# A change to a kernel

A Trainium2 kernel in Tile. Each change is traced through the code before it is run; then its result is given, and at the end why.

## The inputs

From the reference program:

~~~python
D_MODEL = 1024
BATCH = 1
SEQ = 256
DEPTH = 1
PLE_DIM = 256
SGU_CHUNK = 128
SGU_GROUPS = 8
SGU_WIDTH = D_MODEL
SGU_GROUP_DIM = SGU_WIDTH // SGU_GROUPS
ATT_HEADS = 16
HEAD_DIM = 64
ATT_WIDTH = ATT_HEADS * HEAD_DIM
MOBA_BLOCK = 256
MOBA_TOPK = 3
Q_CHUNK = 64
REL_BUCKETS = 32
REL_MAX_DIST = 1024
D_FF = 4 * D_MODEL
EPS = 1e-6
SPLITS = (SGU_WIDTH, SGU_WIDTH, ATT_WIDTH, ATT_WIDTH, ATT_WIDTH, D_MODEL, D_MODEL)
IN_COLS = sum(SPLITS)
_gather_blocks = jax.vmap(jax.vmap(lambda blocks, idx: blocks[idx]))
SSD_HEAD_DIM = 64
D_SSD = D_MODEL
SSD_HEADS = D_SSD // SSD_HEAD_DIM
SSD_GROUPS = 2
SSD_STATE = 128
CONV_K = 4
SSD_CHUNK = 128
CONV_CH = D_SSD + 2 * SSD_GROUPS * SSD_STATE
ATTN_HEAD_DIM = 64
D_ATTN = D_MODEL
ATTN_Q_HEADS = D_ATTN // ATTN_HEAD_DIM
ATTN_KV_HEADS = 2
Q_PER_KV = ATTN_Q_HEADS // ATTN_KV_HEADS
D_KV = ATTN_KV_HEADS * ATTN_HEAD_DIM
WINDOW = 128
ATTN_SCALE = ATTN_HEAD_DIM ** -0.5
D_MIX = D_SSD + D_ATTN
MOE_GROUPS = 8
TOP_K = 2
def setup_inputs(seed=0):
    out = dict(first_inputs(seed))
    for name, value in second_inputs(seed + 1).items():
        if name != "x":
            out[name + "_2"] = value
    return out
def setup_inputs(seed=0):
    import zlib
    import numpy as np
    out = dict(_drawn_inputs(seed))
    spreads = {}
    factors = {'ln_v_g': 3.988,
     'ln_v_b': 6.666,
     'norm_ple_g': 5.083,
     'conv_b_2': 2.727,
     'd_skip_2': 6.491,
     'ssd_norm_2': 3.778,
     'attn_sinks_2': 5.111,
     'attn_norm_2': 2.793,
     'norm_ffn_2': 4.178,
     'norm_final_2': 2.818}
    for name, (base, spread) in spreads.items():
        noise = np.random.default_rng([zlib.crc32(name.encode()), seed]).standard_normal(out[name].shape)
        drawn = base * np.exp(spread * noise) if base else spread * noise
        out[name] = __import__('jax').numpy.asarray(drawn.astype(out[name].dtype))
    for name, factor in factors.items():
        out[name] = (out[name] * factor).astype(out[name].dtype)
    return out
~~~

## The kernel

This version passes the check below.

~~~python
from contextlib import ExitStack
import concourse.bass as bass
import concourse.tile as tile
from concourse import mybir
from concourse._compat import with_exitstack
from concourse.masks import make_identity
F32 = mybir.dt.float32
F32R = mybir.dt.float32r
I32 = mybir.dt.int32
AF = mybir.ActivationFunctionType
OP = mybir.AluOpType
AX = mybir.AxisListType
PSUM = bass.MemoryType.PSUM
DRAM = bass.MemoryType.DRAM
P = 128
S = 256
NT = 2
D = 1024
KD = D // P
EPS = 1e-6
NEG = -1e30
H = 16
HD = 64
BUCKETS = 32
BIASW = 384
@with_exitstack
def mega(ctx, tc, a, out, dbg=None):
    nc = tc.nc
    a = {n: (v[0] if v.shape[0] == 1 and len(v.shape) > 1 else v) for n, v in a.items()}
    dbg = dbg or {}
    def dump(name, t):
        if name in dbg:
            nc.gpsimd.dma_start(dbg[name], t)
    def pool(stack, name, bufs=1, **kw):
        return stack.enter_context(tc.tile_pool(name=name, bufs=bufs, **kw))
    cst = pool(ctx, "cst")
    rawp = pool(ctx, "rawp", bufs=4)
    wp = pool(ctx, "wp", bufs=6)
    act = pool(ctx, "act")
    gp = pool(ctx, "gp", bufs=2)
    tt = pool(ctx, "tt")
    sm = pool(ctx, "sm", bufs=4)
    drp = pool(ctx, "drp", space=DRAM)
    acc = pool(ctx, "acc", bufs=5, space=PSUM)
    mm = pool(ctx, "mm", bufs=3, space=PSUM)
    def row(ap, n, name, p=gp, tag="g"):
        t = p.tile([P, n], F32, tag=tag, name=name)
        nc.gpsimd.dma_start(t, bass.AP(tensor=ap.tensor, offset=ap.offset, ap=[[0, P], [1, n]]))
        return t
    xres = act.tile([P, NT, D], F32, name="xres")
    for t in range(NT):
        nc.sync.dma_start(xres[:, t, :], a["x"][t * P:(t + 1) * P, :])
    g_mix = row(a["norm_mix_g"], D, "g_mix")
    ident = cst.tile([P, P], F32, name="ident")
    make_identity(nc, ident)
    negh = cst.tile([P, 1], F32, name="negh")
    nc.gpsimd.memset(negh, -0.5)
    ones = cst.tile([P, P], F32, name="ones")
    nc.gpsimd.memset(ones, 1.0)
    tri = cst.tile([P, P], F32, name="tri")
    nc.gpsimd.affine_select(tri, ones, [[1, P]], OP.is_ge, 0.0, base=0, channel_multiplier=-1)
    gtm = cst.tile([P, P], F32, name="gtm")
    nc.gpsimd.affine_select(gtm, ones, [[-1, P]], OP.is_gt, 0.0, base=0, channel_multiplier=1)
    ltm = cst.tile([P, P], F32, name="ltm")
    nc.gpsimd.affine_select(ltm, ones, [[1, P]], OP.is_gt, 0.0, base=0, channel_multiplier=-1)
    raws = [rawp]
    def load(ap, shape):
        raw = raws[0].tile([P] + shape, F32, tag="raw", name="raw")
        raws.append(raws.pop(0))
        nc.sync.dma_start(raw, ap)
        return raw
    def split(raw, shape, buf=None):
        hi, lo = buf or [wp.tile([P] + shape, F32R, tag="w" + x, name="w" + x) for x in ("hi", "lo")]
        nc.scalar.copy(hi, raw)
        nc.vector.tensor_tensor(lo, raw, hi.bitcast(F32), op=OP.subtract)
        return hi, lo
    def mm3(ps, l, r, lsel, rsel, first, last):
        nc.tensor.matmul(ps, l[0][lsel], r[0][rsel], start=first, stop=False)
        nc.tensor.matmul(ps, l[0][lsel], r[1][rsel], start=False, stop=False)
        nc.tensor.matmul(ps, l[1][lsel], r[0][rsel], start=False, stop=last)
    def rms(src, dst, gain, n=D, inplace=False):
        ss = sm.tile([P, 1], F32, tag="ss", name="ss")
        sq = gp.tile([P, D], F32, tag="xn", name="sq") if inplace else dst
        nc.scalar.activation(sq, src, AF.Square, accum_out=ss)
        nc.vector.tensor_scalar(ss, ss, 1.0 / n, EPS, op0=OP.mult, op1=OP.add)
        rs = sm.tile([P, 1], F32, tag="rs", name="rs")
        nc.gpsimd.tensor_tensor(rs, ss, negh, op=OP.pow)
        nc.vector.scalar_tensor_tensor(dst, src, rs, gain, op0=OP.mult, op1=OP.mult)
    def split_ps(hi, lo, ps, scale=None):
        if scale is None:
            nc.scalar.copy(hi, ps)
            nc.vector.tensor_tensor(lo, ps, hi.bitcast(F32), op=OP.subtract)
        else:
            nc.scalar.mul(hi, ps, scale)
            nc.vector.scalar_tensor_tensor(lo, ps, scale, hi.bitcast(F32), op0=OP.mult, op1=OP.subtract)
    def to_t(src, hl, t, k0=0, n=KD, pp=(mm, "mm"), scale=None):
        for q in range(0, n, 4):
            w = min(4, n - q)
            ps = pp[0].tile([P, 4, P], F32, tag=pp[1], name="tps")
            for i in range(w):
                nc.tensor.transpose(ps[:, i, :], src[:, (q + i) * P:(q + i + 1) * P], ident)
            sl = (slice(None), slice(k0 + q, k0 + q + w), slice(t * P, (t + 1) * P))
            split_ps(hl[0][sl], hl[1][sl], ps[:, :w, :], scale)
    def hl_tile(p, shape, name):
        return (p.tile(shape, F32R, name=name + "hi", tag=name + "hi"),
                p.tile(shape, F32R, name=name + "lo", tag=name + "lo"))
    ts = lambda t: slice(t * P, (t + 1) * P)
    al = slice(None)
    def block_a(hT, w, n0s, evac, spare=(), hook=lambda: None):
        v = w.rearrange("(k p) n -> p k n", p=P)
        ps, ws = [], []
        for n0 in n0s:
            for c in range(2):
                raw = load(v[:, 4 * c:4 * c + 4, n0:n0 + 512], [4, 512])
                for i in range(2):
                    buf = None if len(ws) < 6 else [x[:, len(ws) - 6] for x in spare]
                    ws.append(split(raw[:, 2 * i:2 * i + 2, :], [2, 512], buf))
        for t in range(NT):
            for n, n0 in enumerate(n0s):
                ps = mm.tile([P, 512], F32, tag="mm", name="pa")
                for k in range(KD):
                    mm3(ps, hT, ws[4 * n + k // 2], (al, k, ts(t)), (al, k % 2, al), k == 0, k == KD - 1)
                evac(n, t, ps)
                hook()
            if t == 0:
                now()
    def block_b(hT, ap, evac):
        raw = load(ap, [KD, 2 * P])
        ps = mm.tile([P, 2, S], F32, tag="mm", name="pb")
        for j in range(2):
            wt = split(raw[:, :, j * P:(j + 1) * P], [KD, P])
            for k in range(KD):
                mm3(ps[:, j, :], wt, hT, (al, k, al), (al, k, al), k == 0, k == KD - 1)
        evac(ps)
    def rows_of(w, order=None):
        v = w.rearrange("(k p) n -> p k n", p=P)
        raw = None
        for kk in order or range(w.shape[0] // P):
            if kk % 2 == 0:
                raw = load(v[:, kk:kk + 2, :], [2, D])
            yield split(raw[:, kk % 2, :], [D])
    def accs(p=None, tag="acc"):
        p = p or acc
        return [[p.tile([P, 512], F32, tag=tag, name="po") for _ in range(2)] for _ in range(NT)]
    def row_mm(ps, l, wt, k, t, first, last):
        for n in range(2):
            mm3(ps[t][n], l, wt, (al, k, ts(t)), (al, slice(n * 512, n * 512 + 512)), first, last)
    def out_proj(hTs, w, done, late=4, ps=None, order=None):
        order = order or list(range(w.shape[0] // P))
        ps = ps or accs()
        held = []
        mm_ = lambda kk, wt, t: row_mm(ps, hTs[kk // KD], wt, kk % KD, t, kk == order[0], kk == order[-1])
        for i, wt in enumerate(rows_of(w, order)):
            if i >= len(order) - late:
                held.append((order[i], wt))
                continue
            for t in range(NT):
                mm_(order[i], wt, t)
            yield
        for t in range(NT):
            for kk, wt in held:
                mm_(kk, wt, t)
            done(t, ps[t])
    def wide(name):
        return tuple(tt.tile([P, KD, S], F32R, tag=name + x, name=name + x) for x in ("hi", "lo"))
    hT = wide("hT")
    def normed(t, gain):
        xn = gp.tile([P, D], F32, tag="xn", name="xn")
        rms(xres[:, t, :], xn, gain)
        return xn
    def add_res(t, ps):
        for n in range(2):
            sl = slice(n * 512, (n + 1) * 512)
            nc.vector.tensor_tensor(xres[:, t, sl], xres[:, t, sl], ps[n], op=OP.add)
    xn0, xn1 = (normed(t, g_mix) for t in range(NT))
    to_t(xn0, hT, 0)
    later = [lambda: to_t(xn1, hT, 1, pp=(acc, "acc"))]
    def now():
        for f in later:
            f()
        later.clear()
    b1 = ExitStack()
    bp = pool(b1, "bp")
    tp = pool(b1, "tp", bufs=2)
    qT = bp.tile([P, H // 2, S], F32, name="qT")
    kT = bp.tile([P, H // 2, S], F32, name="kT")
    vat = tt.tile([P, NT, D], F32, tag="atTlo", name="vat")
    w_in = a["w_in"]
    w_in_v = w_in.rearrange("(k p) n -> p k n", p=P)
    vs = bp.tile([P, NT, D], F32, name="vs")
    us = bp.tile([P, NT, D], F32, name="us")
    for dst, n0 in ((vs, 1024), (us, 0)):
        for i in range(2):
            block_a(hT, w_in, [n0 + i * 512],
                    lambda n, t, ps: nc.scalar.activation(dst[:, t, i * 512:(i + 1) * 512], ps, AF.Gelu_apprx_tanh))
    rbt = bp.tile([64, H], F32, name="rbt")
    nc.vector.memset(rbt[32:64, :], NEG)
    nc.gpsimd.dma_start(rbt[0:BUCKETS, :], a["rel_bias"])
    hot = tp.tile([BUCKETS + 1, BIASW], F32, tag="s", name="hot")
    nc.gpsimd.dma_start(hot, a["hot"])
    pbias = acc.tile([P, 512], F32, tag="acc", name="pbias")
    nc.tensor.matmul(pbias[:H, :BIASW], rbt[:BUCKETS + 1, :], hot, start=True, stop=True)
    brow = tp.tile([H, BIASW], F32, tag="pT", name="brow")
    nc.vector.tensor_copy(brow, pbias[:H, :BIASW])
    bdr = drp.tile([H, P, BIASW - 1], F32, name="bdr")
    nc.gpsimd.dma_start(bdr, brow[:, None, :BIASW - 1].to_broadcast([H, P, BIASW - 1]))
    W = bp.tile([P, H, S], F32, name="W")
    nc.gpsimd.dma_start(W, bass.AP(tensor=bdr.tensor, offset=bdr.offset + P - 1,
                                   ap=[[BIASW - 2, P], [P * (BIASW - 1), H], [1, S]]))
    wsg = gp.tile([P, 8, P], F32, tag="xn", name="wsg")
    nc.scalar.dma_start(wsg, a["w_sgu_spatial"].rearrange("g t s -> t g s"))
    wsT = bp.tile([P, 8, P], F32, name="wsT")
    for q in range(2):
        ps = acc.tile([P, 4, P], F32, tag="acc", name="wps")
        for i in range(4):
            nc.tensor.transpose(ps[:, i, :], wsg[:, 4 * q + i, :], ident)
        nc.vector.tensor_tensor(wsT[:, 4 * q:4 * q + 4, :], ps, tri[:, None, :].to_broadcast([P, 4, P]), op=OP.mult)
    bsr = tp.tile([8, P], F32, tag="sg", name="bsr")
    nc.gpsimd.dma_start(bsr, a["b_sgu_spatial"])
    ps = acc.tile([P, 512], F32, tag="acc", name="bps")
    nc.tensor.transpose(ps[:, :8], bsr, ident[:8, :8])
    bsg = bp.tile([P, 8], F32, name="bsg")
    nc.vector.tensor_copy(bsg, ps[:, :8])
    g_ln = row(a["ln_v_g"], D, "g_ln")
    b_ln = row(a["ln_v_b"], D, "b_ln")
    for t in range(NT):
        st = sm.tile([P, 2, 6], F32, tag="st", name="st")
        for i in range(2):
            nc.vector.bn_stats(st[:, i, :], vs[:, t, i * 512:(i + 1) * 512])
        mv = sm.tile([P, 2], F32, tag="mv", name="mv")
        nc.vector.bn_aggr(mv, st)
        ve = sm.tile([P, 1], F32, tag="ss", name="ve")
        nc.vector.tensor_scalar(ve, mv[:, 1:2], EPS, None, op0=OP.add)
        rs = sm.tile([P, 1], F32, tag="rs", name="rs")
        nc.gpsimd.tensor_tensor(rs, ve, negh, op=OP.pow)
        nc.vector.tensor_scalar(vs[:, t, :], vs[:, t, :], mv[:, 0:1], rs, op0=OP.subtract, op1=OP.mult)
        nc.vector.tensor_tensor(vs[:, t, :], vs[:, t, :], g_ln, op=OP.mult)
        nc.vector.tensor_tensor(vs[:, t, :], vs[:, t, :], b_ln, op=OP.add)
        for q in range(2):
            ps = acc.tile([P, 4, P], F32, tag="acc", name="sps")
            for i in range(4):
                g = 4 * q + i
                nc.tensor.matmul(ps[:, i, :], wsT[:, g, :], vs[:, t, g * P:(g + 1) * P], start=True, stop=True)
            for i in range(4):
                g = 4 * q + i
                nc.vector.scalar_tensor_tensor(us[:, t, g * P:(g + 1) * P], ps[:, i, :], bsg[:, g:g + 1],
                                               us[:, t, g * P:(g + 1) * P], op0=OP.add, op1=OP.mult)
    dump("ya", us)
    for i in range(2):
        block_a(hT, w_in, [4096 + i * 512],
                lambda n, t, ps: nc.vector.tensor_copy(vat[:, t, i * 512:(i + 1) * 512], ps))
    for dst, n0 in ((qT, 2048), (kT, 3072)):
        for i in range(4):
            block_b(hT, w_in_v[:, :, n0 + i * 256:n0 + (i + 1) * 256],
                    lambda ps: nc.vector.tensor_copy(dst[:, 2 * i:2 * i + 2, :], ps))
    yb = tt.tile([P, NT, D], F32, tag="atThi", name="yb")
    lsum = bp.tile([P, NT, H], F32, name="lsum")
    dump("qT", qT)
    dump("W", W)
    def attention():
        for t in range(NT):
            kn = P * (t + 1)
            for half in range(2):
                pav = acc.tile([P, 8, HD], F32, tag="acc", name="pav")
                for jq in range(2):
                    psc = [acc.tile([P, 2, S], F32, tag="acc", name="psc") for _ in range(2)]
                    for jj in range(2):
                        j = half * 4 + jq * 2 + jj
                        for i in range(2):
                            r = slice(i * HD, (i + 1) * HD)
                            nc.tensor.matmul(psc[i][:, jj, :kn], qT[r, j, ts(t)], kT[r, j, :kn], start=True, stop=True)
                    for i in range(2):
                        h0 = half * 8 + jq * 4 + i
                        s = tp.tile([P, 2, S], F32, name="s")
                        c0 = P * (1 - t)
                        nc.vector.scalar_tensor_tensor(s[:, :, :kn], psc[i][:, :, :kn], HD ** -0.5,
                                                       W[:, h0:h0 + 3:2, c0:c0 + kn], op0=OP.mult, op1=OP.add)
                        nm = sm.tile([P, 2], F32, tag="nm", name="nm")
                        nc.vector.tensor_reduce(nm, s[:, :, :kn], AX.X, OP.max, negate=True)
                        for jj in range(2):
                            h = h0 + 2 * jj
                            nc.scalar.activation(s[:, jj, :kn], s[:, jj, :kn], AF.Exp, bias=nm[:, jj:jj + 1],
                                                 accum_out=lsum[:, t, h:h + 1])
                        pt = acc.tile([P, 4, P], F32, tag="acc", name="pt")
                        for jj in range(2):
                            for kt in range(t + 1):
                                nc.tensor.transpose(pt[:, jj * (t + 1) + kt, :], s[:, jj, ts(kt)], ident)
                        pT = tp.tile([P, 4, P], F32, name="pT")
                        nc.scalar.copy(pT[:, :2 * (t + 1), :], pt[:, :2 * (t + 1), :])
                        for jj in range(2):
                            h = h0 + 2 * jj
                            for kt in range(t + 1):
                                nc.tensor.matmul(pav[:, h - half * 8, :], pT[:, jj * (t + 1) + kt, :],
                                                 vat[:, kt, h * HD:(h + 1) * HD], start=kt == 0, stop=kt == t)
                    yield
                hs = slice(half * 8, half * 8 + 8)
                ri = sm.tile([P, 8], F32, tag="ri", name="ri")
                nc.vector.reciprocal(ri, lsum[:, t, hs])
                nc.vector.tensor_tensor(yb[:, t, half * 512:(half + 1) * 512].rearrange("p (h d) -> p h d", d=HD),
                                        pav, ri[:, :, None].to_broadcast([P, 8, HD]), op=OP.mult)
    units = attention()
    step = lambda: next(units, None)
    sgb = bp.tile([P, NT, D], F32, tag="vs", name="sgb")
    for i in range(2):
        def gate_a(n, t, ps):
            sl = slice(i * 512, (i + 1) * 512)
            sg = tp.tile([P, 512], F32, name="sg")
            nc.scalar.activation(sg, ps, AF.Tanh, scale=0.5)
            nc.vector.scalar_tensor_tensor(us[:, t, sl], sg, 1.0, us[:, t, sl], op0=OP.add, op1=OP.mult)
        block_a(hT, w_in, [5120 + i * 512], gate_a, hook=step)
    for i in range(2):
        block_a(hT, w_in, [6144 + i * 512],
                lambda n, t, ps: nc.scalar.activation(sgb[:, t, i * 512:(i + 1) * 512], ps, AF.Tanh, scale=0.5), hook=step)
    for _ in units:
        pass
    dump("yb", yb)
    dump("merged", us)
    for t in range(NT):
        nc.vector.scalar_tensor_tensor(yb[:, t, :], sgb[:, t, :], 1.0, yb[:, t, :], op0=OP.add, op1=OP.mult)
        nc.vector.tensor_tensor(us[:, t, :], us[:, t, :], yb[:, t, :], op=OP.add)
        to_t(us[:, t, :], hT, t, scale=0.5)
    b1.close()
    b2 = ExitStack()
    fp = pool(b2, "fp", bufs=2)
    prj = fp.tile([P, NT, D], F32, name="prj", bufs=1)
    g_ffn = row(a["norm_ffn_g"], D, "g_ffn")
    def add_norm(gain):
        def done(t, ps):
            add_res(t, ps)
            xn = normed(t, gain)
            if t == 0:
                to_t(xn, hT, t)
            else:
                later.append(lambda: to_t(xn, hT, t, pp=(acc, "acc")))
        return done
    for _ in out_proj([hT], a["w_out"], add_norm(g_ffn)):
        pass
    pin = fp.tile([P, NT, 256], F32, name="pin", bufs=1)
    nc.scalar.dma_start(pin, a["p"][0].rearrange("(t q) d -> q t d", q=P))
    pTs = (fp.tile([P, 2, S], F32R, name="pThi", bufs=1), fp.tile([P, 2, S], F32R, name="pTlo", bufs=1))
    for t in range(NT):
        to_t(pin[:, t, :], pTs, t, n=2)
    wpp = list(rows_of(a["w_ple_proj"]))
    for t in range(NT):
        for n in range(2):
            sl = slice(n * 512, (n + 1) * 512)
            ps = mm.tile([P, 512], F32, tag="mm", name="ppj")
            for k in range(2):
                mm3(ps, pTs, wpp[k], (al, k, ts(t)), (al, sl), k == 0, k == 1)
            nc.vector.tensor_copy(prj[:, t, sl], ps)
    now()
    dump("x1", xres)
    w1v = a["w_ff1"].rearrange("(k p) n -> p k n", p=P)
    NB = 16
    acts = {}
    ff2_rows = rows_of(a["w_ff2"])
    def ff1(b):
        hl = hl_tile(fp, [P, 2, S], "ah")
        def evac(ps):
            r = fp.tile([P, 2, S], F32, name="r")
            nc.scalar.activation(r, ps, AF.Relu)
            nc.vector.tensor_tensor(r, r, r, op=OP.mult)
            split_ps(hl[0], hl[1], r)
        block_b(hT, w1v[:, :, b * 256:(b + 1) * 256], evac)
        acts[b] = hl
    g_ple = row(a["norm_ple_g"], D, "g_ple")
    po = accs()
    ff1(0)
    held = []
    for b in range(NB):
        if b + 1 < NB:
            ff1(b + 1)
        for k in range(2):
            wt = next(ff2_rows)
            if b >= NB - 2:
                held.append((acts[b], wt, k, 2 * b + k))
                continue
            for t in range(NT):
                row_mm(po, acts[b], wt, k, t, b + k == 0, False)
    for t in range(NT):
        for l, wt, k, kk in held:
            row_mm(po, l, wt, k, t, False, kk == 2 * NB - 1)
        add_norm(g_ple)(t, po[t])
    dump("x2", xres)
    g_fin = row(a["norm_final_g"], D, "g_fin")
    g_m2 = row(a["norm_mix_2"], D, "g_m2")
    def spare(name):
        return [tt.tile([P, 2, 2, 512], F32R, tag="atT" + x, name=name + x) for x in ("hi", "lo")]
    tail = {}
    def ple(n, t, ps):
        sl = slice(n * 512, (n + 1) * 512)
        sg = fp.tile([P, 512], F32, name="sg2")
        nc.scalar.activation(sg, ps, AF.Tanh, scale=0.5)
        nc.vector.scalar_tensor_tensor(sg, sg, 1.0, prj[:, t, sl], op0=OP.add, op1=OP.mult)
        nc.vector.scalar_tensor_tensor(xres[:, t, sl], sg, 0.5, xres[:, t, sl], op0=OP.mult, op1=OP.add)
        if n == 1:
            rms(xres[:, t, :], xres[:, t, :], g_fin, inplace=True)
            tail[t] = normed(t, g_m2)
    block_a(hT, a["w_ple_gate"], [0, 512], ple, spare("wg"))
    to_t(tail[0], hT, 0, pp=(acc, "acc"))
    later.append(lambda: to_t(tail[1], hT, 1, pp=(acc, "acc")))
    dump("h0", xres)
    b2.close()
    b3 = ExitStack()
    cp = pool(b3, "cp")
    cq = pool(b3, "cq", bufs=2)
    cwr = rawp.tile([4, 1536], F32, tag="raw", name="cwr")
    nc.gpsimd.dma_start(cwr, a["conv_w_2"])
    cbr = cp.tile([12, P], F32, name="cbr")
    nc.gpsimd.dma_start(cbr, a["conv_b_2"].rearrange("(c p) -> c p", p=P))
    cwT = cp.tile([P, 12, 4], F32, name="cwT")
    cbT = cp.tile([P, 12], F32, name="cbT")
    ps = mm.tile([P, 512], F32, tag="mm", name="cps")
    for c in range(12):
        nc.tensor.transpose(ps[:, 4 * c:4 * c + 4], cwr[:, c * P:(c + 1) * P], ident[:4, :4])
    nc.tensor.transpose(ps[:, 64:76], cbr, ident[:12, :12])
    nc.vector.tensor_scalar(cwT, ps[:, :48].rearrange("p (c k) -> p c k", k=4), 0.5, None, op0=OP.mult)
    nc.vector.tensor_scalar(cbT, ps[:, 64:76], 0.5, None, op0=OP.mult)
    dtb = row(a["dt_bias_2"], H, "dtb", p=cp, tag="dtb")
    alg = row(a["a_log_2"], H, "alg", p=cp, tag="alg")
    dsk = row(a["d_skip_2"], H, "dsk", p=cp, tag="dsk")
    snk = row(a["attn_sinks_2"], H, "snk", p=cp, tag="snk")
    mW = cp.tile([P, S], F32, name="mW")
    nc.gpsimd.memset(mW, 0.0)
    nc.gpsimd.affine_select(mW, mW, [[1, S]], OP.is_gt, NEG, base=0, channel_multiplier=-1)
    nc.gpsimd.affine_select(mW, mW, [[-1, S]], OP.is_ge, NEG, base=P, channel_multiplier=1)
    w2 = a["w_in_2"]
    w2i = w2.rearrange("(k p) n -> p k n", p=P)
    zs = cp.tile([P, NT, D], F32, name="zs")
    def silu2(n, t, ps):
        z = zs[:, t, n * 512:(n + 1) * 512]
        nc.scalar.activation(z, ps, AF.Tanh, scale=0.5)
        nc.vector.scalar_tensor_tensor(z, z, 1.0, ps, op0=OP.add, op1=OP.mult)
    block_a(hT, w2, [0, 512], silu2, spare("wz"))
    k2T = cp.tile([P, S], F32, name="k2T")
    v2 = cp.tile([P, NT, P], F32, name="v2")
    dtx = cp.tile([P, NT, H], F32, name="dtx")
    raw = load(w2i[:, :, 3600:3728], [KD, P])
    rawv = rawp.tile([P, KD, 144], F32, tag="raw", name="rawv")
    nc.sync.dma_start(rawv[:, :, :P], w2i[:, :, 3728:3856])
    nc.scalar.dma_start(rawv[:, :, P:], w2i[:, :, 2560:2576])
    wt = split(raw, [KD, P])
    ps = mm.tile([P, 512], F32, tag="mm", name="pk2")
    for k in range(KD):
        mm3(ps[:, :S], wt, hT, (al, k, al), (al, k, al), k == 0, k == KD - 1)
    nc.vector.tensor_copy(k2T, ps[:, :S])
    ws = [split(rawv[:, 4 * i:4 * i + 4, :], [4, 144]) for i in range(2)]
    for t in range(NT):
        ps = mm.tile([P, 512], F32, tag="mm", name="pv2")
        for k in range(KD):
            mm3(ps[:, :144], hT, ws[k // 4], (al, k, ts(t)), (al, k % 4, al), k == 0, k == KD - 1)
        nc.vector.tensor_copy(v2[:, t, :], ps[:, :P])
        nc.vector.tensor_tensor(dtx[:, t, :], ps[:, P:144], dtb, op=OP.add)
    sp = lambda n: cp.tile([P, NT, H], F32, name=n)
    ab, ee, uu, ll, dd, dt_, av = (sp(n) for n in ("ab", "ee", "uu", "ll", "dd", "dt", "av"))
    nc.vector.scalar_tensor_tensor(ab, dtx, -1.0, dtx, op0=OP.mult, op1=OP.max)
    nc.scalar.activation(ee, ab, AF.Exp, scale=-1.0)
    nc.vector.tensor_scalar(uu, ee, 1.0, None, op0=OP.add)
    nc.scalar.activation(ll, uu, AF.Ln)
    nc.vector.tensor_scalar(dd, uu, 1.0, None, op0=OP.subtract)
    nc.vector.tensor_tensor(dd, ee, dd, op=OP.subtract)
    nc.vector.reciprocal(uu, uu)
    nc.vector.tensor_tensor(dd, dd, uu, op=OP.mult)
    nc.vector.tensor_tensor(ll, ll, dd, op=OP.add)
    nc.vector.scalar_tensor_tensor(dt_, dtx, 0.0, ll, op0=OP.max, op1=OP.add)
    nc.scalar.activation(alg, alg, AF.Exp)
    nc.vector.scalar_tensor_tensor(av, dt_, -1.0, alg[:, None, :].to_broadcast([P, NT, H]), op0=OP.mult, op1=OP.mult)
    dump("dt", dt_)
    q2T = cp.tile([P, 8, S], F32, name="q2T")
    for i in range(4):
        raw = rawp.tile([P, KD, 2, P], F32, tag="raw", name="raw")
        for s in range(2):
            c0 = 2576 + i * P + s * 512
            nc.sync.dma_start(raw[:, :, s, :], w2i[:, :, c0:c0 + P])
        ps = mm.tile([P, 2, S], F32, tag="mm", name="pq2")
        for j in range(2):
            hi = wp.tile([P, KD, P], F32R, tag="whi", name="whi")
            lo = wp.tile([P, KD, P], F32R, tag="wlo", name="wlo")
            src = raw[:, :, :, j * HD:(j + 1) * HD]
            to = lambda w: w.rearrange("p k (s d) -> p k s d", s=2)
            nc.scalar.copy(to(hi), src)
            nc.vector.tensor_tensor(to(lo), src, to(hi).bitcast(F32), op=OP.subtract)
            for k in range(KD):
                mm3(ps[:, j, :], (hi, lo), hT, (al, k, al), (al, k, al), k == 0, k == KD - 1)
        nc.vector.tensor_copy(q2T[:, 2 * i:2 * i + 2, :], ps)
    hb = lambda x, n=HD: x[:, :, None].to_broadcast([P, x.shape[1], n])
    hv = lambda x: x.rearrange("p (h d) -> p h d", d=HD)
    atT = wide("atT")
    g_at = row(a["attn_norm_2"], D, "g_at")
    def window_attention():
        for t in range(NT):
            kn = P * (t + 1)
            c0 = P * (1 - t)
            nma = cq.tile([P, 2, 8], F32, name="nma")
            ls2 = cq.tile([P, 2, 8], F32, name="ls2")
            pav = [acc.tile([P, 8, HD], F32, tag="acc", name="pav2") for _ in range(2)]
            for jq in range(4):
                psc = [acc.tile([P, 2, S], F32, tag="acc", name="psc2") for _ in range(2)]
                js = slice(2 * jq, 2 * jq + 2)
                for jj in range(2):
                    for i in range(2):
                        r = slice(i * HD, (i + 1) * HD)
                        nc.tensor.matmul(psc[i][:, jj, :kn], q2T[r, 2 * jq + jj, ts(t)], k2T[r, :kn], start=True, stop=True)
                for i in range(2):
                    s = cq.tile([P, 2, S], F32, name="s2")
                    nc.vector.scalar_tensor_tensor(s[:, :, :kn], psc[i][:, :, :kn], HD ** -0.5,
                                                   mW[:, None, c0:c0 + kn].to_broadcast([P, 2, kn]), op0=OP.mult, op1=OP.add)
                    mx = sm.tile([P, 2], F32, tag="nm", name="mx")
                    nc.vector.tensor_reduce(mx, s[:, :, :kn], AX.X, OP.max)
                    nc.vector.tensor_tensor(mx, mx, snk[:, 8 * i + 2 * jq:8 * i + 2 * jq + 2], op=OP.max)
                    nc.vector.tensor_scalar(nma[:, i, js], mx, -1.0, None, op0=OP.mult)
                    for jj in range(2):
                        j = 2 * jq + jj
                        nc.scalar.activation(s[:, jj, :kn], s[:, jj, :kn], AF.Exp, bias=nma[:, i, j:j + 1],
                                             accum_out=ls2[:, i, j:j + 1])
                    pt = acc.tile([P, 4, P], F32, tag="acc", name="pt2")
                    for jj in range(2):
                        for kt in range(t + 1):
                            nc.tensor.transpose(pt[:, jj * (t + 1) + kt, :], s[:, jj, ts(kt)], ident)
                    pT = cq.tile([P, 4, P], F32, name="pT2")
                    nc.scalar.copy(pT[:, :2 * (t + 1), :], pt[:, :2 * (t + 1), :])
                    for jj in range(2):
                        for kt in range(t + 1):
                            nc.tensor.matmul(pav[i][:, 2 * jq + jj, :], pT[:, jj * (t + 1) + kt, :],
                                             v2[:, kt, i * HD:(i + 1) * HD], start=kt == 0, stop=kt == t)
                yield
            nc.vector.tensor_tensor(nma, nma, snk.rearrange("p (i j) -> p i j", i=2), op=OP.add)
            nc.scalar.activation(nma, nma, AF.Exp)
            nc.vector.tensor_tensor(ls2, ls2, nma, op=OP.add)
            nc.vector.reciprocal(ls2, ls2)
            at = gp.tile([P, D], F32, tag="xn", name="at")
            for i in range(2):
                nc.vector.tensor_tensor(hv(at[:, i * 512:(i + 1) * 512]), pav[i], hb(ls2[:, i, :]), op=OP.mult)
            dump("at%d" % t, at)
            xn = gp.tile([P, D], F32, tag="xn", name="xn")
            rms(at, xn, g_at)
            to_t(xn, atT, t)
    units = window_attention()
    xbT = cp.tile([P, 12, S], F32, name="xbT")
    for i in (4, 5, 0, 1, 2, 3):
        def conv(ps):
            for j in range(2):
                c = 2 * i + j
                y = cq.tile([P, S], F32, name="cy")
                nc.scalar.activation(y, ps[:, j, :], AF.Identity, bias=cbT[:, c:c + 1], scale=cwT[:, c, 3:4])
                for sft in range(1, 4):
                    nc.vector.scalar_tensor_tensor(y[:, sft:], ps[:, j, :S - sft], cwT[:, c, 3 - sft:4 - sft],
                                                   y[:, sft:], op0=OP.mult, op1=OP.add)
                nc.scalar.activation(xbT[:, c, :], y, AF.Tanh)
                nc.vector.scalar_tensor_tensor(xbT[:, c, :], xbT[:, c, :], 1.0, y, op0=OP.add, op1=OP.mult)
        block_b(hT, w2i[:, :, 1024 + i * 256:1024 + (i + 1) * 256], conv)
        next(units, None)
    g_ssd = row(a["ssd_norm_2"], D, "g_ssd")
    stT = cp.tile([P, 2, 512], F32, name="stT")
    def ssd():
        for c in range(NT):
            xsA = cq.tile([P, D], F32, name="xsA", bufs=1)
            for q in range(2):
                ps = mm.tile([P, 4, P], F32, tag="mm", name="xps")
                for i in range(4):
                    nc.tensor.transpose(ps[:, i, :], xbT[:, 4 * q + i, ts(c)], ident)
                nc.scalar.copy(xsA[:, q * 512:(q + 1) * 512], ps.rearrange("p a b -> p (a b)"))
            xdt = cq.tile([P, D], F32, name="xdt", bufs=1)
            nc.vector.tensor_tensor(hv(xdt), hv(xsA), hb(dt_[:, c, :]), op=OP.mult)
            yield
            cbm = cq.tile([P, 2, P], F32, name="cbm", bufs=1)
            ps = mm.tile([P, 512], F32, tag="mm", name="pcb")
            for g in range(2):
                nc.tensor.matmul(ps[:, g * P:(g + 1) * P], xbT[:, 8 + g, ts(c)], xbT[:, 10 + g, ts(c)], start=True, stop=True)
            nc.vector.tensor_tensor(cbm, ps[:, :S].rearrange("p (g l) -> p g l", g=2),
                                    tri[:, None, :].to_broadcast([P, 2, P]), op=OP.mult)
            ps = mm.tile([P, 512], F32, tag="mm", name="pac")
            nc.tensor.matmul(ps[:, :H], tri if c else gtm, av[:, c, :], start=True, stop=True)
            edc = cq.tile([P, H], F32, name="edc")
            nc.scalar.activation(edc, ps[:, :H], AF.Exp)
            yield
            y = gp.tile([P, D], F32, tag="xn", name="y")
            nc.vector.tensor_tensor(hv(y), hv(xsA), hb(dsk), op=OP.mult)
            for g in range(2):
                gs = slice(g * 512, (g + 1) * 512)
                mts = []
                for q in range(2):
                    h0 = 8 * g + 4 * q
                    rr = cq.tile([P, 4, P], F32, name="rr")
                    nc.vector.tensor_tensor(rr, tri[:, None, :].to_broadcast([P, 4, P]), hb(av[:, c, h0:h0 + 4], P),
                                            op=OP.mult)
                    mt = cq.tile([P, 4, P], F32, name="mt", bufs=3)
                    ps = mm.tile([P, 4, P], F32, tag="mm", name="pseg")
                    nc.tensor.matmul(ps, gtm, rr, start=True, stop=True)
                    nc.scalar.activation(mt, ps, AF.Exp)
                    nc.vector.tensor_tensor(mt, mt, cbm[:, g:g + 1, :].to_broadcast([P, 4, P]), op=OP.mult)
                    mts.append(mt)
                yield
                ps = mm.tile([P, 8, HD], F32, tag="mm", name="pyd")
                for i in range(8):
                    h = 8 * g + i
                    nc.tensor.matmul(ps[:, i, :], mts[i // 4][:, i % 4, :], xdt[:, h * HD:(h + 1) * HD], start=True, stop=True)
                nc.vector.tensor_tensor(hv(y[:, gs]), hv(y[:, gs]), ps, op=OP.add)
                if c == 1:
                    po2 = mm.tile([P, 8, HD], F32, tag="mm", name="pyo")
                    nc.tensor.matmul(po2, xbT[:, 10 + g, ts(c)], stT[:, g, :], start=True, stop=True)
                    t2 = cq.tile([P, 8, HD], F32, tag="rr", name="t2")
                    nc.vector.tensor_tensor(t2, po2, hb(edc[:, 8 * g:8 * g + 8]), op=OP.mult)
                    nc.vector.tensor_tensor(hv(y[:, gs]), hv(y[:, gs]), t2, op=OP.add)
            yield
            if c == 0:
                ba = cq.tile([P, 2, P], F32, name="ba", bufs=1)
                ps = mm.tile([P, 4, P], F32, tag="mm", name="pba")
                for g in range(2):
                    nc.tensor.transpose(ps[:, g, :], xbT[:, 8 + g, ts(0)], ident)
                nc.scalar.copy(ba, ps[:, :2, :])
                nc.vector.tensor_tensor(hv(xdt), hv(xdt), hb(edc), op=OP.mult)
                for g in range(2):
                    ps = mm.tile([P, 512], F32, tag="mm", name="pst")
                    nc.tensor.matmul(ps, ba[:, g, :], xdt[:, g * 512:(g + 1) * 512], start=True, stop=True)
                    nc.vector.tensor_copy(stT[:, g, :], ps)
            if c == 0:
                dump("y0", y)
            else:
                dump("y1", y)
            yield
            nc.vector.scalar_tensor_tensor(y, y, 0.5, zs[:, c, :], op0=OP.mult, op1=OP.mult)
            ss = sm.tile([P, 2], F32, tag="ss2", name="ss2")
            for g in range(2):
                gs = slice(g * 512, (g + 1) * 512)
                nc.scalar.activation(xdt[:, gs], y[:, gs], AF.Square, accum_out=ss[:, g:g + 1])
            nc.vector.tensor_scalar(ss, ss, 1.0 / 512, EPS, op0=OP.mult, op1=OP.add)
            rs = sm.tile([P, 2], F32, tag="rs2", name="rs2")
            nc.gpsimd.tensor_tensor(rs, ss, negh.to_broadcast([P, 2]), op=OP.pow)
            for g in range(2):
                gs = slice(g * 512, (g + 1) * 512)
                nc.vector.scalar_tensor_tensor(y[:, gs], y[:, gs], rs[:, g:g + 1], g_ssd[:, gs], op0=OP.mult, op1=OP.mult)
            yield
            to_t(y, hT, c)
            yield
    def weave(x, y, n=1):
        live = True
        while live:
            live = next(x, 0) is None
            for _ in range(n):
                live = (next(y, 0) is None) or live
    scan = ssd()
    weave(units, scan)
    b3.close()
    NG, NE, F = 8, 8, 512
    rawm = pool(ctx, "rawm", bufs=5)
    mp = pool(ctx, "mp")
    mq = pool(ctx, "mq", bufs=2)
    g_f2 = row(a["norm_ffn_2"], D, "g_f2")
    wr = mp.tile([P, KD, NG + NG * NE], F32, name="wr")
    nc.gpsimd.dma_start(wr[:, :, :NG], a["w_router_group_2"].rearrange("(p k) g -> p k g", k=KD))
    nc.gpsimd.dma_start(wr[:, :, NG:], a["w_router_expert_2"].rearrange("(p k) g -> p k g", k=KD))
    lg = mp.tile([P, NT, NG + NG * NE], F32, name="lg")
    tAT = {}
    def router(t, ps):
        add_res(t, ps)
        if t == 0:
            tAT["A"] = mp.tile([P, NT, KD, P], F32, name="tA")
        tA = tAT["A"]
        tT = wp.tile([P, KD, P], F32, tag="whi", name="tT")
        xn = gp.tile([P, D], F32, tag="xn", name="xn")
        rms(xres[:, t, :], xn, g_f2)
        nc.vector.tensor_copy(tA[:, t, :, :], xn.rearrange("q (p k) -> q k p", k=KD))
        for q in range(2):
            ps = mm.tile([P, 4, P], F32, tag="mm", name="tps")
            for i in range(4):
                nc.tensor.transpose(ps[:, i, :], tA[:, t, 4 * q + i, :], ident)
            nc.scalar.copy(tT[:, 4 * q:4 * q + 4, :], ps)
        ps = mm.tile([P, 512], F32, tag="mm", name="plg")
        for k in range(KD):
            nc.tensor.matmul(ps[:, :72], tT[:, k, :], wr[:, k, :], start=k == 0, stop=k == KD - 1)
        nc.vector.tensor_copy(lg[:, t, :], ps[:, :72])
    for _ in out_proj([hT, atT], a["w_out_2"], router, order=list(range(8, 16)) + list(range(8))):
        pass
    tA = tAT["A"]
    dump("h1", xres)
    rdx = cst.tile([P, 8], F32, name="rdx")
    nc.gpsimd.iota(rdx, pattern=[[-1, 8]], base=8, channel_multiplier=0, allow_small_or_imprecise_dtypes=True)
    slot = cst.tile([P, P], F32, name="slot")
    nc.gpsimd.iota(slot, pattern=[[1, P]], base=0, channel_multiplier=0, allow_small_or_imprecise_dtypes=True)
    rb = rdx[:, None, :].to_broadcast([P, NT, 8])
    b8 = lambda x: x[:, :, None].to_broadcast([P, NT, 8])
    r1 = lambda n: mp.tile([P, NT], F32, name=n)
    r8 = lambda n: mp.tile([P, NT, 8], F32, name=n)
    def first_max(x, mx, oh, sc):
        nc.vector.tensor_reduce(mx, x, AX.X, OP.max)
        nc.vector.tensor_tensor(oh, x, b8(mx), op=OP.is_equal)
        nc.vector.tensor_tensor(oh, oh, rb, op=OP.mult)
        m2 = sm.tile([P, NT], F32, tag="fm", name="fm")
        nc.vector.tensor_reduce(m2, oh, AX.X, OP.max)
        nc.vector.tensor_tensor(oh, oh, b8(m2), op=OP.is_equal)
    gm, G, tmp, pg = r1("gm"), r8("G"), r8("tmp"), r1("pg")
    gl = lg[:, :, :8]
    first_max(gl, gm, G, tmp)
    nc.vector.tensor_tensor(tmp, gl, b8(gm), op=OP.subtract)
    nc.scalar.activation(tmp, tmp, AF.Exp)
    nc.vector.tensor_reduce(pg, tmp, AX.X, OP.add)
    nc.vector.reciprocal(pg, pg)
    sel = mp.tile([P, NT, 8, 8], F32, name="sel")
    for t in range(NT):
        nc.vector.tensor_tensor(sel[:, t], lg[:, t, 8:].rearrange("p (g e) -> p e g", g=8),
                                G[:, t, None, :].to_broadcast([P, 8, 8]), op=OP.mult)
    ing = r8("ing")
    nc.vector.tensor_reduce(ing, sel, AX.X, OP.add)
    m1, o1, m2, o2 = r1("m1"), r8("o1"), r1("m2"), r8("o2")
    first_max(ing, m1, o1, tmp)
    nc.vector.scalar_tensor_tensor(ing, o1, -3e38, ing, op0=OP.mult, op1=OP.add)
    first_max(ing, m2, o2, tmp)
    nc.vector.tensor_tensor(m2, m2, m1, op=OP.subtract)
    nc.scalar.activation(m2, m2, AF.Exp)
    nc.vector.tensor_scalar(m1, m2, 1.0, None, op0=OP.add)
    nc.vector.reciprocal(m1, m1)
    nc.vector.tensor_tensor(m1, m1, pg, op=OP.mult)
    nc.vector.tensor_tensor(m2, m2, m1, op=OP.mult)
    wsel = r8("wsel")
    nc.vector.tensor_tensor(o1, o1, b8(m1), op=OP.mult)
    nc.vector.tensor_tensor(o2, o2, b8(m2), op=OP.mult)
    nc.vector.tensor_tensor(wsel, o1, o2, op=OP.add)
    dump("wsel", wsel)
    rank = r1("rank")
    for t in range(NT):
        ps = mm.tile([P, 512], F32, tag="mm", name="prk")
        nc.tensor.matmul(ps[:, :8], ltm, G[:, t, :], start=True, stop=t == 0)
        if t:
            nc.tensor.matmul(ps[:, :8], ones, G[:, 0, :], start=False, stop=True)
        nc.vector.tensor_tensor(tmp[:, t, :], ps[:, :8], G[:, t, :], op=OP.mult)
    nc.vector.tensor_reduce(rank, tmp, AX.X, OP.add)
    key = r8("key")
    nc.vector.tensor_scalar(key, G, -4096.0, 4096.0, op0=OP.mult, op1=OP.add)
    nc.vector.tensor_tensor(key, key, b8(rank), op=OP.add)
    dump("key", key)
    ps = mm.tile([P, 512], F32, tag="mm", name="pct")
    for t in range(NT):
        nc.tensor.matmul(ps[:, :8], ones, G[:, t, :], start=t == 0, stop=t == 1)
    over = mp.tile([P, 8], F32, name="over")
    nc.vector.tensor_scalar(over, ps[:, :8], float(P), None, op0=OP.is_gt)
    ovi = mp.tile([P, 2], F32, name="ovi")
    nc.vector.tensor_reduce(ovi[:, 0:1], over, AX.X, OP.max)
    nc.vector.tensor_scalar(tmp[:, 0, :], rdx, -1.0, 8.0, op0=OP.mult, op1=OP.add)
    nc.vector.tensor_tensor(over, over, tmp[:, 0, :], op=OP.mult)
    nc.vector.tensor_reduce(ovi[:, 1:2], over, AX.X, OP.max)
    ovx = mp.tile([P, 2], I32, name="ovx")
    nc.vector.tensor_copy(ovx, ovi)
    key2 = r1("key2")
    nc.vector.tensor_scalar(key2, rank, -float(P), None, op0=OP.add)
    ev = lambda w: w.rearrange("e (p k) n -> p e k n", p=P)
    wg, wu, wd = ev(a["w_gate_2"]), ev(a["w_up_2"]), ev(a["w_down_2"])
    xgb = tuple(tt.tile([P, 2, KD, P], F32R, tag="hT" + x, name="xg" + x) for x in ("hi", "lo"))
    def prepare(keys, b):
        oh = mq.tile([P, NT, P], F32, name="oh", bufs=1)
        for t in range(NT):
            nc.vector.tensor_scalar(oh[:, t, :], slot, keys[t], None, op0=OP.is_equal)
        xg = [x[:, b] for x in xgb]
        for q in range(2):
            ps = acc.tile([P, 4, P], F32, tag="acc", name="pgx")
            for i in range(4):
                for t in range(NT):
                    nc.tensor.matmul(ps[:, i, :], tA[:, t, 4 * q + i, :], oh[:, t, :], start=t == 0, stop=t == 1)
            split_ps(xg[0][:, 4 * q:4 * q + 4, :], xg[1][:, 4 * q:4 * q + 4, :], ps)
        gw = mq.tile([P, 8], F32, name="gw")
        ps = mm.tile([P, 512], F32, tag="mm", name="pgw")
        for t in range(NT):
            nc.tensor.matmul(ps[:, :8], oh[:, t, :], wsel[:, t, :], start=t == 0, stop=t == 1)
        nc.vector.tensor_copy(gw, ps[:, :8])
        ohT = mq.tile([P, NT, P], F32R, name="ohT")
        ps = mm.tile([P, 4, P], F32, tag="mm", name="poh")
        for t in range(NT):
            nc.tensor.transpose(ps[:, t, :], oh[:, t, :], ident)
        nc.scalar.copy(ohT, ps[:, :NT, :])
        return xg, gw, ohT
    def parts(w, e, kk, n):
        for c in range(2):
            raw = load(w[:, e, c * kk // 2:(c + 1) * kk // 2, :], [kk // 2, n])
            for i in range(2):
                yield split(raw[:, i * kk // 4:(i + 1) * kk // 4, :], [kk // 4, n])
    def up(e, col, xg, gw):
        pp = []
        for w in (wg, wu):
            ps = mm.tile([P, 512], F32, tag="mm", name="pgu")
            for c, wt in enumerate(parts(w, e, KD, F)):
                for k in range(2):
                    mm3(ps, xg, wt, (al, 2 * c + k, al), (al, k, al), c + k == 0, c + k == 4)
            pp.append(ps)
        hid = mq.tile([P, F], F32, name="hid")
        nc.scalar.activation(hid, pp[0], AF.Silu)
        nc.vector.scalar_tensor_tensor(hid, pp[1], gw[:, col:col + 1], hid, op0=OP.mult, op1=OP.mult)
        return hid
    def tr(hid):
        ps = mm.tile([P, 4, P], F32, tag="mm", name="pht")
        hl = hl_tile(mq, [P, 4, P], "hidT")
        for i in range(4):
            nc.tensor.transpose(ps[:, i, :], hid[:, i::4], ident)
        split_ps(hl[0], hl[1], ps)
        return hl
    def down(e, hl, pd, first, last):
        for c, wt in enumerate(parts(wd, e, 4, D)):
            for n in range(2):
                mm3(pd[n], hl, wt, (al, c, al), (al, 0, slice(n * 512, n * 512 + 512)),
                    first and c == 0, last and c == 3)
    def collect(pd):
        yg = (gp.tile([P, D], F32R, tag="xn", name="yghi"), gp.tile([P, D], F32R, tag="xn", name="yglo"))
        for n in range(2):
            split_ps(yg[0][:, n * 512:(n + 1) * 512], yg[1][:, n * 512:(n + 1) * 512], pd[n])
        return yg
    def scatter(yg, ohT):
        for t in range(NT):
            for n in range(2):
                sl = slice(n * 512, (n + 1) * 512)
                ps = acc.tile([P, 512], F32, tag="acc", name="psct")
                for i in range(2):
                    nc.tensor.matmul(ps, ohT[:, t, :], yg[i][:, sl], start=i == 0, stop=i == 1)
                nc.vector.tensor_tensor(xres[:, t, sl], xres[:, t, sl], ps, op=OP.add)
    def moe(groups, expert):
        ready = {0: prepare(groups[0], 0)}
        n = len(groups) * NE
        pds, hids, back = {}, {}, None
        for i in range(n + 1):
            g, e = divmod(i, NE)
            if i < n:
                hid = up(expert(g, e), e, ready[g][0], ready[g][1])
            if i:
                g1, e1 = divmod(i - 1, NE)
                if e1 == 0:
                    pds[g1] = [acc.tile([P, 512], F32, tag="acc", name="pd") for _ in range(2)]
                down(expert(g1, e1), hids.pop(i - 1), pds[g1], e1 == 0, e1 == NE - 1)
                if e1 == NE - 1:
                    back = (collect(pds.pop(g1)), ready[g1][2])
                if e1 == 3 and g1 + 1 < len(groups):
                    ready[g1 + 1] = prepare(groups[g1 + 1], (g1 + 1) % 2)
            if i < n:
                hids[i] = tr(hid)
            if back and (e == 1 or i == n):
                scatter(*back)
                back = None
    raws.append(rawm)
    raws[:] = [rawp, rawm] * 4 + [rawm]
    moe([[key[:, t, g:g + 1] for t in range(NT)] for g in range(NG)], lambda g, e: g * NE + e)
    flag = nc.values_load(ovx[0:1, 0:1], min_val=0, max_val=1, skip_runtime_bounds_check_because="it is 0 or 1")
    base = nc.values_load(ovx[0:1, 1:2], engines=(mybir.EngineType.SP,), min_val=0, max_val=NG - 1,
                          skip_runtime_bounds_check_because="a group's index")
    with tc.If(flag > 0):
        moe([[key2[:, t:t + 1] for t in range(NT)]], lambda g, e: bass.ds(base * NE + e, 1))
    dump("h2", xres)
    g_nf = row(a["norm_final_2"], D, "g_nf")
    for t in range(NT):
        xn = gp.tile([P, D], F32, tag="xn", name="xn")
        rms(xres[:, t, :], xn, g_nf)
        nc.sync.dma_start(out[0, t * P:(t + 1) * P, :], xn)
_INS = ['x', 'p', 'norm_mix_g', 'w_in', 'w_sgu_spatial', 'b_sgu_spatial', 'ln_v_g', 'ln_v_b', 'rel_bias', 'w_out',
        'norm_ffn_g', 'w_ff1', 'w_ff2', 'norm_ple_g', 'w_ple_gate', 'w_ple_proj', 'norm_final_g', 'norm_mix_2',
        'w_in_2', 'conv_w_2', 'conv_b_2', 'dt_bias_2', 'a_log_2', 'd_skip_2', 'ssd_norm_2', 'attn_sinks_2',
        'attn_norm_2', 'w_out_2', 'norm_ffn_2', 'w_router_group_2', 'w_router_expert_2', 'w_gate_2', 'w_up_2',
        'w_down_2', 'norm_final_2']
_EDGES = list(range(17)) + [21, 27, 35, 46, 59, 77, 99, 128, 166, 216]
def _bias_onehot():
    import numpy as np
    hot = np.zeros((BUCKETS + 1, BIASW), np.float32)
    for m in range(BIASW):
        dist = S - 1 - m
        b = BUCKETS if dist < 0 else max(i for i, e in enumerate(_EDGES) if e <= dist)
        hot[b, m] = 1.0
    return hot
def kernel(**inputs):
    import numpy as _np
    import concourse.bacc as _bacc
    import concourse.tile as _tile
    from concourse import mybir as _mybir
    from concourse.bass_utils import run_bass_kernel_spmd as _run
    nc = _bacc.Bacc("TRN2", target_bir_lowering=False, num_devices=1)
    arrays, args = {}, {}
    for name in _INS + ["hot"]:
        arr = _bias_onehot() if name == "hot" else _np.ascontiguousarray(inputs[name])
        arrays[f"in_{name}_dram"] = arr
        args[name] = nc.dram_tensor(f"in_{name}_dram", arr.shape, _mybir.dt.from_np(arr.dtype), kind="ExternalInput").ap()
    o = nc.dram_tensor("out_0_dram", (1, S, D), F32, kind="ExternalOutput").ap()
    with _tile.TileContext(nc, schedule_with_timeline_sim=True) as tc:
        mega(tc, args, o)
    r = _run(nc, [arrays], core_ids=[0])
    return r.results[0]["out_0_dram"]
~~~

## The check

Each version is built for the chip and then run in the instruction-level simulator with its race detector on. The run must end, and the outputs must be finite and agree with the reference within bounds. A version can fail by a data race, a semaphore race, a deadlock, NaN or inf, wrong values, a read of memory that it has not written, or a refusal by the build. The simulator fills memory that was never written with NaN and refuses most reads of bytes that still belong to an earlier tile. Tile gives a tile its slot at its first write; tiles of one tag take their slots in the order in which the code first writes them, while other ready work may be reordered; a deadlock over slots is found when the kernel is built. The race detector takes semaphore waits and drains, with what follows from them, as order. Queue order serves between TensorE's matmuls and transposes, except in the row-tile case below; on another engine it does not order a compute instruction's write after an earlier compute instruction's read, whatever the distance. It also counts as data races, when nothing orders them, two engines on one PSUM bank and 32-partition quadrant, reads included; two matmuls from different row tiles of one tiling mode into one bank and quadrant; and two Pool instructions in which different Q7 cores both read or both write the same 16 partitions, the cores being counted from each operand's start partition. A wait on an engine's compute instruction covers its earlier compute instructions. Most reads of SBUF or PSUM bytes last written under another tensor's name are refused, padding included.

## Change 1, to the kernel above

~~~diff
--- before.py
+++ after.py
@@ -63,11 +63,15 @@
     nc.gpsimd.affine_select(gtm, ones, [[-1, P]], OP.is_gt, 0.0, base=0, channel_multiplier=1)
     ltm = cst.tile([P, P], F32, name="ltm")
     nc.gpsimd.affine_select(ltm, ones, [[1, P]], OP.is_gt, 0.0, base=0, channel_multiplier=-1)
-    raws = [rawp]
-    def load(ap, shape):
-        raw = raws[0].tile([P] + shape, F32, tag="raw", name="raw")
-        raws.append(raws.pop(0))
-        nc.sync.dma_start(raw, ap)
+    ring = []
+    last_load = [None]
+    def load(ap, shape, **kw):
+        if ring:
+            ring.append(ring.pop(0))
+            raw = ring[-1].rearrange("p (a b) -> p a b", a=shape[0])
+        else:
+            raw = rawp.tile([P] + shape, F32, tag="raw", name="raw")
+        last_load[0] = nc.sync.dma_start(raw, ap, **kw)
         return raw
     def split(raw, shape, buf=None):
         hi, lo = buf or [wp.tile([P] + shape, F32R, tag="w" + x, name="w" + x) for x in ("hi", "lo")]
@@ -713,6 +717,8 @@
     nc.vector.tensor_tensor(m1, m1, pg, op=OP.mult)
     nc.vector.tensor_tensor(m2, m2, m1, op=OP.mult)
     wsel = r8("wsel")
+    osel = r8("osel")
+    nc.vector.tensor_tensor(osel, o1, o2, op=OP.add)
     nc.vector.tensor_tensor(o1, o1, b8(m1), op=OP.mult)
     nc.vector.tensor_tensor(o2, o2, b8(m2), op=OP.mult)
     nc.vector.tensor_tensor(wsel, o1, o2, op=OP.add)
@@ -741,6 +747,14 @@
     nc.vector.tensor_reduce(ovi[:, 1:2], over, AX.X, OP.max)
     ovx = mp.tile([P, 2], I32, name="ovx")
     nc.vector.tensor_copy(ovx, ovi)
+    for t in range(NT):
+        nc.vector.tensor_tensor(sel[:, t], G[:, t, :, None].to_broadcast([P, 8, 8]),
+                                osel[:, t, None, :].to_broadcast([P, 8, 8]), op=OP.mult)
+    ps = mm.tile([P, 512], F32, tag="mm", name="pct")
+    for t in range(NT):
+        nc.tensor.matmul(ps[:, :64], ones, sel[:, t].rearrange("p g e -> p (g e)"), start=t == 0, stop=t == 1)
+    many = mp.tile([P, 64], I32, name="many")
+    nc.vector.tensor_copy(many, ps[:, :64])
     key2 = r1("key2")
     nc.vector.tensor_scalar(key2, rank, -float(P), None, op0=OP.add)
     ev = lambda w: w.rearrange("e (p k) n -> p e k n", p=P)
@@ -768,16 +782,28 @@
             nc.tensor.transpose(ps[:, t, :], oh[:, t, :], ident)
         nc.scalar.copy(ohT, ps[:, :NT, :])
         return xg, gw, ohT
-    def parts(w, e, kk, n):
+    def parts(w, e, kk, n, **kw):
         for c in range(2):
-            raw = load(w[:, e, c * kk // 2:(c + 1) * kk // 2, :], [kk // 2, n])
+            raw = load(w[:, e, c * kk // 2:(c + 1) * kk // 2, :], [kk // 2, n], **kw)
             for i in range(2):
                 yield split(raw[:, i * kk // 4:(i + 1) * kk // 4, :], [kk // 4, n])
+    conds = {}
+    def wanted(e):
+        if not isinstance(e, int) or e < 2:
+            return {}
+        if e not in conds:
+            ins, (n,) = nc.values_load_multi_w_load_instructions(
+                many[0:1, e:e + 1], engines=(mybir.EngineType.SP,), min_val=0, max_val=S, skip_runtime_bounds_check_because="a count")
+            for x in ins:
+                tc.add_manual_dep(x.ins, last_load[0].ins.name, mybir.DependencyInfo(
+                    mybir.DependencyClass.NoSync, mybir.DependencyReason.DATA), reason="few registers at a time")
+            conds[e] = {"cond": n > 0}
+        return conds[e]
     def up(e, col, xg, gw):
         pp = []
         for w in (wg, wu):
             ps = mm.tile([P, 512], F32, tag="mm", name="pgu")
-            for c, wt in enumerate(parts(w, e, KD, F)):
+            for c, wt in enumerate(parts(w, e, KD, F, **wanted(e))):
                 for k in range(2):
                     mm3(ps, xg, wt, (al, 2 * c + k, al), (al, k, al), c + k == 0, c + k == 4)
             pp.append(ps)
@@ -793,7 +819,7 @@
         split_ps(hl[0], hl[1], ps)
         return hl
     def down(e, hl, pd, first, last):
-        for c, wt in enumerate(parts(wd, e, 4, D)):
+        for c, wt in enumerate(parts(wd, e, 4, D, **wanted(e))):
             for n in range(2):
                 mm3(pd[n], hl, wt, (al, c, al), (al, 0, slice(n * 512, n * 512 + 512)),
                     first and c == 0, last and c == 3)
@@ -832,8 +858,9 @@
             if back and (e == 1 or i == n):
                 scatter(*back)
                 back = None
-    raws.append(rawm)
-    raws[:] = [rawp, rawm] * 4 + [rawm]
+    for i in range(9):
+        p = rawm if i % 2 or i > 6 else rawp
+        ring.append(p.tile([P, 4 * F], F32, tag="raw", name="ring"))
     moe([[key[:, t, g:g + 1] for t in range(NT)] for g in range(NG)], lambda g, e: g * NE + e)
     flag = nc.values_load(ovx[0:1, 0:1], min_val=0, max_val=1, skip_runtime_bounds_check_because="it is 0 or 1")
     base = nc.values_load(ovx[0:1, 1:2], engines=(mybir.EngineType.SP,), min_val=0, max_val=NG - 1,
~~~

### Trace

1. The hunks, in order.
- `load`: `raws` becomes `ring` and `last_load`. With `ring` empty it takes a `rawp` tile of tag "raw"; otherwise a view of a persistent tile. `**kw` goes to `dma_start`.
- `osel` [P,2,8] in `mp`, equal to `o1 + o2`.
- `sel` rewritten, one more `mm` tile "pct" with columns :64, and `many` [P,64] I32 in `mp`.
- `parts` passes `**kw`; `wanted(e)` loads `many[0:1, e]` into an SP register, adds a NoSync edge, and returns `cond`.
- `up` and `down` pass `wanted(e)`.
- Nine tiles [P,2048] F32 of tag "raw", from `rawp` or `rawm`, fill `ring`.

2. Does the ring fit the slots? `p = rawm if i % 2 or i > 6 else rawp`: i = 1,3,5,7 are odd, and i = 8 exceeds 6, so `rawm` gets 5 tiles and has `bufs=5`. i = 0,2,4,6 go to `rawp`, 4 tiles, `bufs=4`. All nine are live to the end. The earlier `rawp` tiles must be released first: the last ones are the `w_out_2` raws, read by `split` inside `out_proj`, which ends in `router` and needs nothing from the experts. No later code asks `rawp` for another tile, since `load` takes the ring branch from here on. Each tile is 2048×4 = 8192 bytes per partition, the same as [4,512] and [2,1024] before. Slots and sizes match; no cycle.

3. Views. `parts(w, e, KD, F)` loads [4,512]: `a=4` gives b = 512. `parts(wd, e, 4, D)` loads [2,1024]: `a=2` gives b = 1024. Both views cover all 2048 elements, so every executed load writes the whole tile.

4. Rotation. `ring.append(ring.pop(0))` then `ring[-1]`: load number L uses tile L mod 9. Order of loads in `moe`:
- i=0: `up(0)`, loads 0-3, tiles 0-3.
- i=1: `up(1)`, loads 4-7, tiles 4-7; `down(0)`, loads 8, 9, tiles 8, 0.
- i=2: `up(2)`, loads 10-13, tiles 1-4; `down(1)`, loads 14, 15, tiles 5, 6.
- i=64: `down(63)` only, loads 382, 383 (64×6 = 384 in all), tiles 4, 5.

`e < 2` returns `{}`, so loads 0-9 are unconditional and cover all nine tiles. The first conditional load is number 10. A skipped load therefore leaves a tile written earlier under its own name, and `split` reads finite weights of another expert or matrix. This is what closes the suspicion of an unwritten read.

5. Is a tile overwritten before its readers are traced? `parts` issues a load, yields two `split`s of it, and only then issues the next load. Reuse comes nine loads later, on the same tile, so Tile sees the write after the reads of `nc.scalar.copy(hi, raw)` and the `tensor_tensor` for `lo`, and places waits. The DMA's readers wait on its completion. How a skipped `cond` DMA meets that wait lies in the builder; the Trainium skill does not say, and no printed line waits by hand.

6. `osel`. It is traced before `o1` and `o2` are scaled by `b8(m1)` and `b8(m2)`, so it reads the one-hot masks. `first_max` picks one position; the second call runs after `ing += o1 * -3e38`, so `o2` differs from `o1`. `osel` is 0 or 1. Its neighbours on VectorE overwrite `o1` and `o2`; these are accesses to pool tiles, whose write-after-read dependencies Tile tracks. All operands start at partition 0.

7. The counts. `sel[:, t][p, g, e] = G[p,t,g] * osel[p,t,e]`. The earlier reader of `sel`, `tensor_reduce(ing, sel, ...)`, is traced well before. The flattening "(g e)" gives column g×8+e, and `expert` is `g * NE + e`, the same index. `ones` as lhsT sums over 128 tokens; `start=t == 0, stop=t == 1` makes one group alone in its bank, 64 fp32 columns. Every partition holds the count, 0 to 256, inside `max_val=S`. `tensor_copy(many, ps[:, :64])` reads PSUM on VectorE, which is legal, and writes int32 to SBUF; small integers convert exactly. The load `many[0:1, e:e + 1]` reads written bytes.

8. Does a skipped expert add anything? `many[e] == 0` means no token of group g chose expert e, so `wsel[:, t, e]` is 0 for each such token. `gw = oh.T @ wsel` selects rows through `key[:, t, g]`; tokens outside the group have key 4096+rank and match no slot, and empty slots give 0. So `gw[:, col]` is 0 on all slots. `hid = pp[1] * gw * silu(pp[0])`: both products use stale weights of ordinary size against normed `xg`, so they are finite, and `hid` is zero. `down` then adds 0 × finite stale weights into `pd`. `up` and `down` share `conds[e]`. If the skipped expert is first or last of its group, the matmuls still run with `first` and `last`, because only the DMA carries `cond`. The sum is unchanged. With 512 choices over 64 experts, an average of 8, few or no skips occur.

9. The `pgu` flags `c + k == 0` and `c + k == 4` are untouched: c runs 0-3, k 0-1, so they mark the first and last trips.

10. The manual edge. For e=2, `wanted` runs before `parts` starts, so `last_load[0]` is load 9, from `down(0)`. The register load is queued behind it on SP, and loads 10-13 follow. Load 9 waits for the splits of load 0; the register load needs `many`, which depends only on the router. Neither depends on loads 10-13, so the edge closes no cycle. In general the register for e is made at i=e and last used at `down(e)` in i=e+1, after the one for e+1 is made: about two live values on SP. Register allocation itself is not printed.

11. The overflow branch. In `tc.If(flag > 0)`, `e` is `bass.ds(...)`, not an int, so `wanted` returns `{}` and `conds` is untouched. The loads are unconditional and continue at tile 384 mod 9 = 6. The ring tiles were first written outside the block and keep their slots, so nothing waits for a raw slot there.

12. Space. `osel` adds 64 bytes and `many` 256 bytes per partition; raw slots stay at 9×8192. The removed `raws` lines held no wait beyond slot release, which step 5 replaces.

13. Weighing. No printed line shows a fault. The riskiest new access is `split` reading a ring tile after a skipped load; `if not isinstance(e, int) or e < 2` closes it, since loads 0-9 fill all nine tiles, and zero `gw` removes the stale values. What remains lies outside the printed lines: first a build refusal over `cond` or SP registers, then a hang or semaphore fault on a skipped DMA. The forecast is a pass.

Verdict before the run: it passes the check (chance of passing: 77 in 100).

### Result

The version passed the check.

## Why change 1 passed

A near version read memory that it had not written, or went out of bounds:

~~~text
RuntimeError: Attempt to read data for sbuf tensor raw_6889 (id: 1011) accessed memory that's potentially conflicting with
  - raw_6623 (line 69, id: 957)
~~~

From that version to this one:

~~~diff
--- before.py
+++ after.py
@@ -64,9 +64,12 @@
     ltm = cst.tile([P, P], F32, name="ltm")
     nc.gpsimd.affine_select(ltm, ones, [[1, P]], OP.is_gt, 0.0, base=0, channel_multiplier=-1)
-    raws = [rawp]
+    ring = []
     last_load = [None]
     def load(ap, shape, **kw):
-        raw = raws[0].tile([P] + shape, F32, tag="raw", name="raw")
-        raws.append(raws.pop(0))
+        if ring:
+            ring.append(ring.pop(0))
+            raw = ring[-1].rearrange("p (a b) -> p a b", a=shape[0])
+        else:
+            raw = rawp.tile([P] + shape, F32, tag="raw", name="raw")
         last_load[0] = nc.sync.dma_start(raw, ap, **kw)
         return raw
@@ -856,6 +859,7 @@
                 scatter(*back)
                 back = None
-    raws.append(rawm)
-    raws[:] = [rawp, rawm] * 4 + [rawm]
+    for i in range(9):
+        p = rawm if i % 2 or i > 6 else rawp
+        ring.append(p.tile([P, 4 * F], F32, tag="raw", name="ring"))
     moe([[key[:, t, g:g + 1] for t in range(NT)] for g in range(NG)], lambda g, e: g * NE + e)
     flag = nc.values_load(ovx[0:1, 0:1], min_val=0, max_val=1, skip_runtime_bounds_check_because="it is 0 or 1")
~~~

The place most likely to break is `split` reading a raw buffer whose `dma_start` carries `cond` and is skipped because `many[e]` is 0. The deciding rule is in the check's statement and the message: most reads of SBUF or PSUM bytes last written under another tensor's name are refused.

The near version already passed `**kw` to `dma_start`, but took a new tile for each load with `raws[0].tile(...)`. A skipped load there leaves the new tile unwritten, with its slot still holding an earlier raw tile's bytes. The message shows that pair: `raw_6889` is read while the bytes belong to `raw_6623`. The reader is likely `nc.scalar.copy(hi, raw)`, after a skipped load; the message names neither. The original kernel has the same allocation line, and no load there carries `cond`.

Two pieces of code keep this version right. `ring.append(p.tile([P, 4 * F], ...))` makes nine lasting tiles, 4 in `rawp` and 5 in `rawm`, so a buffer keeps its name across loads. `e < 2` leaves loads 0 to 9 unconditional, which writes all nine before load 10, the first conditional one. Stale weights are finite, and `gw[:, col:col + 1]` is zero for an unchosen expert, so they add nothing. Skipped DMAs on a chip: not run.

The trace in hindsight. Step 4 decided it: loads 0-9 fill all nine tiles under their own names.

Step 9 is right: "so they mark the first and last trips". With c in 0-3 and k in 0-1, `c + k == 0` holds at (0,0) alone and `c + k == 4` at (3,1) alone, which are those trips; recounted, the step stands, as do the tile numbers in steps 4 and 11. 

Step 8's "few or no skips occur" was a guess; the near version's failure makes at least one skip likely. Steps 5 and 10 rested on unprinted builder behaviour; the pass settles the build, the SP registers and, likely, the waits on a skipped DMA, in the simulator only.

To carry over. When a load is made conditional while its readers still run, check that all the bytes they read were already written under the same tile's name whatever the condition, as here by an unconditional load into a lasting tile. Then check that a zero factor cancels the stale, finite values downstream.
